# A change to a kernel

A Trainium2 kernel in raw Bass. Each change is traced through the code before it is run; then its result is given, and at the end why.

## The inputs

From the reference program:

~~~python
D_MODEL = 1024
BATCH = 1
SEQ = 512
DEPTH = 1
GRID_W = 64
CTX_LEN = 256
ATTN_HEADS = 4
ATTN_QK_DIM = 64
ATTN_V_DIM = 2 * ATTN_QK_DIM
ATTN_WIDTH = ATTN_HEADS * ATTN_V_DIM
QKV_WIDTH = 3 * ATTN_WIDTH
AXIS_DIM = ATTN_QK_DIM // 2
ROPE_THETA = 10000.0
Q_BLOCK = 128
POOL_WIDTH = D_MODEL - ATTN_WIDTH
POOL_WINDOWS = (2, 4, 8, 16)
N_POOL_GROUPS = len(POOL_WINDOWS)
POOL_GROUP = POOL_WIDTH // N_POOL_GROUPS
IN_WIDTH = QKV_WIDTH + POOL_WIDTH
N_EXPERTS = 64
TOP_K = 8
N_GROUPS = 8
TOPK_GROUPS = 4
EXPERT_DIM = 256
SHARED_DIM = 256
ROUTED_SCALE = 2.5
EXPERT_BLOCK = 256
EPS = 1e-6
kernel_name = "hybrid_diffattn_pool_moe_dit_layer"
_drawn_inputs = setup_inputs
def setup_inputs(seed: int = 0) -> dict:
    key = jax.random.key(seed)
    ks = jax.random.split(key, 32)
    f32 = jnp.float32
    L, D, E, F, FS = DEPTH, D_MODEL, N_EXPERTS, EXPERT_DIM, SHARED_DIM
    def nrm(k, shape, scale=1.0):
        return jax.random.normal(k, shape, f32) * scale
    def gain(k, shape, s=0.05):
        return 1.0 + s * jax.random.normal(k, shape, f32)
    return {
        "x": nrm(ks[0], (BATCH, SEQ, D)),
        "c": nrm(ks[1], (BATCH, D)),
        "ctx": nrm(ks[2], (BATCH, CTX_LEN, D)),
        "c_ctx": nrm(ks[3], (D,)),
        "w_ada": nrm(ks[4], (L, D, 6 * D), D ** -0.5),
        "b_ada": nrm(ks[5], (L, 6 * D), 0.01),
        "g_pre_mix": gain(ks[6], (L, D)),
        "g_post_mix": gain(ks[7], (L, D)),
        "g_pre_ffn": gain(ks[8], (L, D)),
        "g_post_ffn": gain(ks[9], (L, D)),
        "w_in": nrm(ks[10], (L, D, IN_WIDTH), D ** -0.5),
        "lambda_q1": nrm(ks[11], (L, ATTN_QK_DIM), 0.1),
        "lambda_k1": nrm(ks[12], (L, ATTN_QK_DIM), 0.1),
        "lambda_q2": nrm(ks[13], (L, ATTN_QK_DIM), 0.1),
        "lambda_k2": nrm(ks[14], (L, ATTN_QK_DIM), 0.1),
        "g_subln": gain(ks[15], (L, ATTN_V_DIM)),
        "w_pool": nrm(ks[16], (L, N_POOL_GROUPS, POOL_GROUP, POOL_GROUP), POOL_GROUP ** -0.5),
        "b_pool": nrm(ks[17], (L, POOL_WIDTH), 0.01),
        "pool_scale": gain(ks[18], (L, POOL_WIDTH), 0.1),
        "w_out": nrm(ks[19], (L, D, D), D ** -0.5),
        "w_router": nrm(ks[20], (L, D, E), D ** -0.5),
        "router_bias": nrm(ks[21], (L, E), 0.01),
        "w_e_gate": nrm(ks[22], (L, E, D, F), D ** -0.5),
        "w_e_up": nrm(ks[23], (L, E, D, F), D ** -0.5),
        "w_e_down": nrm(ks[24], (L, E, F, D), F ** -0.5),
        "w_sh_gate": nrm(ks[25], (L, D, FS), D ** -0.5),
        "w_sh_up": nrm(ks[26], (L, D, FS), D ** -0.5),
        "w_sh_down": nrm(ks[27], (L, FS, D), FS ** -0.5),
    }
def setup_inputs(seed=0):
    import zlib
    import numpy as np
    out = dict(_drawn_inputs(seed))
    spreads = {}
    factors = {}
    for name, (base, spread) in spreads.items():
        noise = np.random.default_rng([zlib.crc32(name.encode()), seed]).standard_normal(out[name].shape)
        drawn = base * np.exp(spread * noise) if base else spread * noise
        out[name] = __import__('jax').numpy.asarray(drawn.astype(out[name].dtype))
    for name, factor in factors.items():
        out[name] = (out[name] * factor).astype(out[name].dtype)
    return out
~~~

## The kernel

This version passes the check below. Parts that the changes do not touch are left out, as marked.

~~~python
from contextlib import ExitStack
import concourse.bass as bass
import numpy as np
from concourse import mybir
F32 = mybir.dt.float32
F32R = mybir.dt.float32r
I32 = mybir.dt.int32
U32 = mybir.dt.uint32
ALU = mybir.AluOpType
ACT = mybir.ActivationFunctionType
AX = mybir.AxisListType.X
P = 128
D = 1024
KD = D // P
T = 512
NT = T // P
CTX = 256
NC_ = CTX // P
KEYS = CTX + T
# ... lines 20 to 31 left out
FAR = 8192.0
NE = E + 1
SUB = 64
MAXB = 128
# ... lines 36 to 40 left out
TP = T + 2 * PAD
NB = 5
C_ID = 0
C_TRI = C_ID + P
C_ONE = C_TRI + P
C_IOTA = C_ONE + P
C_JLT = C_IOTA + IOTA
C_TOK = C_JLT + 64
C_U = C_TOK + NT
C_HALF = C_U + 1
# ... lines 51 to 57 stand in the diff
    c[:, C_ID:C_ID + P] = np.eye(P)
    f = p % 64
    freqs = (np.float32(10000.0) ** (-np.arange(0, 32, 2, dtype=np.float32) / np.float32(32))).astype(np.float32)
    t = np.arange(T)
    pos = np.where((f // 32 == 0)[:, None], (t // GRID_W)[None], (t % GRID_W)[None]).astype(np.float32)
    angle = (pos * freqs[f % 16][:, None]).astype(np.float32)
    rope = np.zeros((P, 2 * T), np.float32)
    rope[:, :T] = np.cos(angle)
    rope[:, T:] = np.sin(angle) * np.where(f % 32 < 16, -1.0, 1.0)[:, None]
    c[:, C_TRI:C_TRI + P] = p[:, None] < p[None]
# ... lines 68 to 70 left out
    for a in range(NT):
        c[:, C_TOK + a] = 2 * (a * P + p) - FAR
    c[:, C_U] = p
    c[:, C_HALF] = FAR + p // SUB
    c[:, C_LO:C_LO + P] = (p % SUB + 1)[None]
    fac = np.ones((4, 2, 8), np.float32)
    for g, w in enumerate(WINDOWS):
        for side, ts in enumerate((range(8), range(T - 8, T))):
            for i, tt in enumerate(ts):
# ... lines 80 to 85 stand in the diff
        def sb(name, shape, dt=F32):
            return ctx.enter_context(nc.sbuf_tensor(name, shape, dt))
        def sem(name):
            return ctx.enter_context(nc.semaphore(name))
        xres = sb("xres", [P, NT, D])
        cst = sb("cst", [P, NCONST])
        rows = sb("rows", [P, 4096])
        vec = sb("vec", [P, 192])
        lamtab = sb("lamtab", [P, 256])
# ... lines 95 to 101 stand in the diff
        with ExitStack() as first:
            def sb1(name, shape, dt=F32):
                return first.enter_context(nc.sbuf_tensor(name, shape, dt))
            ring = sb1("ring", [P, 24576])
            actT = sb1("actT", [P, 6144])
            heads = sb1("heads", [P, 10240])
            rope = sb1("rope", [P, 2 * T])
        assert nc.sbuf_base == base
        with ExitStack() as second:
# ... lines 111 to 113 left out
            cur_g = sb2("cur_g", [P, 2, 2, KD, P])
            cur_d = sb2("cur_d", [P, 2, FJ, D // 2])
            xg = sb2("xg", [P, 2, D // 2])
        with ExitStack() as third:
            def sb3(name, shape, dt=F32):
                return third.enter_context(nc.sbuf_tensor(name, shape, dt))
            acc = sb3("acc", [P, 2, NT, D])
            fscr = sb3("fscr", [P, D])
        psum = ctx.enter_context(nc.psum_tensor("psum", [P, 4096], F32))
        pp = [psum[:, 1024 * i:1024 * i + 1024] for i in range(4)]
        lamv = lamtab[:, 0:256].rearrange("p (i n) -> p i n", i=4)
        tab = lamtab[0:1, 0:P + 16].bitcast(I32)
        ident = cst[:, C_ID:C_ID + P]
        ones = cst[:, C_ONE:C_ONE + P]
# ... lines 128 to 135 left out
        xn = rows[:, :].rearrange("p (b k q) -> p b k q", b=4, k=KD)
        hxT = actT[:, 0:4096].rearrange("p (k t) -> p k t", k=KD)
        hcT = actT[:, 4096:6144].rearrange("p (k t) -> p k t", k=KD)
# ... lines 139 to 142 left out
        raw = rows[:, 0:1024].rearrange("p (b t) -> p b t", b=2)
        swp = rows[:, 1024:1536]
        sumA = rows[:, 1536:1536 + TP]
        sumB = rows[:, 2064:2064 + TP]
        wpool = rows[:, 3072:3584].rearrange("p (g e) -> p g e", g=4)
        e12 = [ring[:, c0:c0 + 2 * KEYS].rearrange("p (s n) -> p s n", s=2) for c0 in (6144, 7680, 20480)]
# ... lines 149 to 152 left out
        y1 = ring[:, 20480:22528].rearrange("p (b n) -> p b n", b=2)
# ... lines 154 to 156 left out
        poolT = actT[:, 0:2048].rearrange("p (g t) -> p g t", g=4)
        headT = actT[:, 2048:3072].rearrange("p (b h q) -> p b h q", b=2, h=HEADS)
        arow = rows[:, :].rearrange("p (r n) -> p r n", r=4)
        w_r = actT[:, 3072:3584].rearrange("p (k e) -> p k e", k=KD)
        sct = actT[:, 3584:3840].rearrange("p (c e) -> p c e", c=NT)
        selt = actT[:, 3840:4096].rearrange("p (c e) -> p c e", c=NT)
        m8 = actT[:, 4096:4352]
        brow = actT[:, 4352:4416]
        tnb = actT[:, 4416:4672]
        rt = actT[:, 4672:5952].rearrange("p (s n) -> p s n", s=5)
        lsum = actT[:, 5952:5984].rearrange("p (u s) -> p u s", s=2)
        rl = actT[:, 5984:6016].rearrange("p (u s) -> p u s", s=2)
        ratio = actT[:, 6016:6032]
        nmx = actT[:, 6032:6036].rearrange("p (b s) -> p b s", b=2)
        mx = actT[:, 6104:6108].rearrange("p (b s) -> p b s", b=2)
        gsub8 = actT[:, 6038:6039]
        wk = actT[:, 6040:6072]
        e8 = actT[:, 6072:6104]
        posm = actT[:, 256:512].rearrange("p (c e) -> p c e", c=NT)
        p8 = actT[:, 512:544]
        sblk = actT[:, 576:608]
        nslo = actT[:, 608:640]
        pick = [heads[:, 3072 * i:3072 * i + 1024].rearrange("p (k q) -> p k q", k=TOPK) for i in range(2)]
# ... lines 180 to 186 stand in the diff
        hmid_sh = rows[:, 2304:2560]
        hT_sh = rows[:, 2560:3072].rearrange("p (b j q) -> p b j q", b=2, j=FJ)
        sg = rows[:, 2048:2176]
        hmid = rows[:, 2304:2432]
        hTb = rows[:, 2560:2816].rearrange("p (b q) -> p b q", b=2)
# ... lines 192 to 208 left out
        hrst = vec[:, 164:168]
# ... lines 210 to 273 left out
        s_h = sem("h_ready")
# ... lines 275 to 289 left out
        s_gi = sem("gather_indices_set")
        s_si = sem("scatter_indices_set")
        s_clr = sem("first_blocks_cleared")
        s_ab = sem("slot_onehots")
        s_tm = sem("slot_table_products")
        s_idx = sem("slot_table_kept")
# ... lines 296 to 303 stand in the diff
        s_ht = sem("hidden_transposed")
        s_hte = sem("hidden_evacuated")
        s_dn = sem("down")
        s_yev = sem("down_evacuated")
        s_scat = [sem(f"scattered{i}") for i in range(2)]
# ... lines 309 to 325 left out
        def _(sp):
            wada = kp(a["w_ada"][0], KD)
            sp.dma_start(ctx_in, a["ctx"].rearrange("b (c p) d -> p (b c) d", p=P)).then_inc(s_ctx, 16)
            sp.dma_start(xres[:], a["x"].rearrange("b (c p) d -> p (b c) d", p=P)).then_inc(s_x, 16)
            for i in range(4):
                sp.dma_start(wa[i], wada[:, 2 * i:2 * i + 2, 0:2 * D]).then_inc(s_wa[i], 16)
            win = kp(a["w_in"][0], KD)
            for i, c0 in enumerate((512, 0, 1536, 1024)):
                sp.dma_start(w_in[:, :, c0:c0 + 512], win[:, :, c0:c0 + 512]).then_inc(s_win[i], 16)
# ... lines 335 to 337 left out
            sp.dma_start(part[0:1, :], a["b_ada"][0:1, 2 * D:6 * D]).then_inc(s_brow, 16)
            for k in range(KD):
                for i in range(2):
# ... lines 341 to 344 left out
                    sp.dma_start(wrow[i], wada[:, k, 2 * D + 2048 * i:2 * D + 2048 * i + 2048])\
# ... lines 346 to 348 left out
            for i, name in enumerate(("g_post_mix", "g_pre_ffn", "g_post_ffn")):
                sp.dma_start(grow[:, i, :], a[name].to_broadcast([P, D])).then_inc(s_grow, 16)
# ... lines 351 to 369 left out
            def arrived(n):
                sp.wait_ge(s_wl[n % NB], 48 * (n // NB + 1))
                sp.sem_inc(s_w, 1)
# ... lines 373 to 381 left out
            for t in range(NT):
                sp.wait_ge(s_h, t + 1)
                sp.dma_start(hbuf[t * P:(t + 1) * P, :], y1[:, t % 2, :]).then_inc(s_hst[t % 2], 16)
# ... lines 385 to 395 left out
            for n in range(NB, NE):
# ... lines 397 to 399 left out
                else:
                    if n == NB + 1:
                        sp.wait_ge(s_tab, 1)
                    sp.wait_ge(s_dn, sp.value_load(ltab[0:1, n - NB - 1:n - NB], min_val=NT + 2, max_val=MAXB + NT + 1))
# ... lines 404 to 415 left out
        def _(pool):
# ... lines 417 to 425 left out
            pool.wait_ge(s_brow, 16)
            for k in range(KD):
                pool.wait_ge(s_pmul, k + 1)
                if k:
                    pool.wait_ge(s_part[1], k)
# ... lines 431 to 443 stand in the diff
                pool.indirect_dma_start(srows[q], bass.IndirectOffsetOnAxis(sidx[:, q:q + 1].bitcast(U32), 0),
                                        ysb[:, q, :], None, bounds_check=2 * T - 1, oob_is_err=False,
                                        compute_op=ALU.add).then_inc(s_scat[q], 16)
            pool.wait_ge(s_poolout, 4)
            pool.memset(xg[:], 0.0).then_inc(s_clr, 1)
            def score_of_selected(t):
                pool.wait_ge(s_e8, t + 1)
                pool.tensor_tensor(weq[:, t], weq[:, t], sct[:, t:t + 1, :].to_broadcast([P, TOPK, E]), ALU.mult)\
# ... lines 452 to 458 left out
            pool.memset(cur_d[:, 1], 0.0).then_inc(s_clr, 1)
            pool.wait_ge(s_clr, 2)
# ... lines 461 to 467 left out
            nb = pool.value_load(ntab[0:1, 0:1], min_val=E, max_val=MAXB - 1)
# ... lines 469 to 471 left out
                    scatter(i + (q - 1), 1 - q)
            pairs = (nb + 1) // 2
            scatter(pairs * 2 - 1, 1)
            n_even = pool.snap(pairs * 16 + 16)
# ... lines 476 to 483 stand in the diff
            order = [0]
            def then(ins):
                order[0] += 1
                ins.then_inc(s_ca, 1)
                act.wait_ge(s_ca, order[0])
            act.dma_start(c2[:, 0, :], a["c"][0].rearrange("(p k) -> p k", k=KD)).then_inc(s_c, 16)
            act.dma_start(c2[:, 1, :], a["c_ctx"].rearrange("(p k) -> p k", k=KD)).then_inc(s_c, 16)
            act.dma_start(cst[:], a["consts"]).then_inc(s_cst, 16)
            act.dma_start(gcol, a["g_pre_mix"][0].rearrange("(p k) -> p k", k=KD)).then_inc(s_gb, 16)
            act.dma_start(bcol, a["b_ada"][0, 0:2 * D].rearrange("(r p k) -> p r k", r=2, k=KD)).then_inc(s_gb, 16)
            act.wait_ge(s_c, 32)
            act.activation(sc2.rearrange("p k s -> p s k"), c2, ACT.Silu).then_inc(s_silc, 1)
            for t in range(NC_ + NT):
# ... lines 497 to 500 left out
                src = ctx_in[:, t, :] if t < NC_ else xres[:, t - NC_, :]
                then(act.activation(actT[:, 0:D], src, ACT.Square, accum_out=ssq[:, t:t + 1]))
            act.wait_ge(s_cst, 16)
            act.activation(rstd, ssq, ACT.Sqrt, scale=1.0 / D, bias=cst[:, C_EPS:C_EPS + 1]).then_inc(s_sq, 1)
            def keep_turned(t):
                act.wait_ge(s_tp, t + 1)
                dst = hcT[:, :, t * P:(t + 1) * P] if t < NC_ else hxT[:, :, (t - NC_) * P:(t - NC_ + 1) * P]
                act.copy(dst, pp[t % 2][:, :].rearrange("p (k t) -> p k t", k=KD)).then_inc(s_tev, 1)
# ... lines 509 to 511 left out
            for n in (2, 3):
                last = act.copy(ada2[:, 512 * n:512 * n + 512], pp[2][32 * n:32 * n + 2, 0:512])
# ... lines 514 to 518 left out
            act.sem_inc(s_sq, 1)
            for n in range(22):
                bank = pp[(n % 4) // 2][:, 512 * (n % 2):512 * (n % 2) + 512]
                act.wait_ge(s_ip, n + 1)
                if n < 4:
                    act.copy(kT[:, n, 0:CTX], bank[:, 0:CTX]).then_inc(s_ipe, 1)
                elif n < 12:
                    if n >= 6:
                        act.wait_ge(s_rope, n - 5)
                    act.copy(raw[:, n % 2, :], bank).then_inc(s_ipe, 1)
                elif n < 16:
                    act.copy(pT[:, n - 12, :], bank).then_inc(s_ipe, 1)
                else:
                    act.copy(vv[:, n - 16, :], bank).then_inc(s_ipe, 1)
# ... lines 533 to 536 left out
            def exponentials(u, s):
# ... lines 538 to 541 left out
                c0 = 2 * KEYS * (u % 2) + KEYS * s
                act.activation(e12[u % 3][:, s, :], psum[:, c0:c0 + KEYS], ACT.Exp, bias=nmx[:, u % 2, s:s + 1],
                               scale=SCALE, accum_out=lsum[:, u, s:s + 1]).then_inc(s_exp, 1)
            def keep_probabilities(u):
# ... lines 546 to 548 left out
                act.copy(aT[:, u % 2].rearrange("p (b c) q -> p b (c q)", b=2),
# ... lines 550 to 573 left out
            act.activation(orst, ossq, ACT.Sqrt, scale=1.0 / P, bias=cst[:, C_EPS:C_EPS + 1]).then_inc(s_ors, 1)
# ... lines 575 to 580 left out
            def y_rms(t):
                act.wait_ge(s_y, t + 1)
                then(act.activation(junk, pp[t % 2], ACT.Square, accum_out=yssq[:, t:t + 1]))
                act.activation(yrst[:, t:t + 1], yssq[:, t:t + 1], ACT.Sqrt, scale=1.0 / D,
                               bias=cst[:, C_EPS:C_EPS + 1]).then_inc(s_yrs, 1)
            def h_rms(t):
                act.wait_ge(s_x1, t + 1)
                then(act.activation(junk, xres[:, t, :], ACT.Square, accum_out=hssq[:, t:t + 1]))
                act.activation(hrst[:, t:t + 1], hssq[:, t:t + 1], ACT.Sqrt, scale=1.0 / D,
                               bias=cst[:, C_EPS:C_EPS + 1]).then_inc(s_hrs, 1)
            def keep_h_turned(t):
                act.wait_ge(s_htp, t + 1)
                act.copy(hTt[t], pp[3].rearrange("p (k t) -> p k t", k=KD)).then_inc(s_hte0, 1)
# ... lines 594 to 596 left out
            def table_of(func):
                then(act.activation(vec[:, 188:189], cst[:, C_EPS:C_EPS + 1], func))
# ... lines 599 to 603 left out
            def shared_keep(n):
# ... lines 605 to 607 left out
                act.copy(hT_sh[:, n % 2], pp[1][:, 512:512 + F].rearrange("p (j q) -> p j q", j=FJ)).then_inc(s_hte, 1)
            def shared_rows(n):
                act.wait_ge(s_dn, n + 1)
                act.copy(ysh[n], pp[3 if n == 2 else 0]).then_inc(s_yev, 1)
                act.wait_ge(s_yev, n + 1)
                act.dma_start(sums[0][n * P:(n + 1) * P, :], ysh[n]).then_inc(s_sh_st, 16)
            def pick_rows(c):
# ... lines 615 to 618 left out
                if c >= 2:
                    act.wait_ge(s_tm, c - 1)
                for k in range(TOPK):
                    last = act.activation(pick[c % 2][:, k, :], cst[:, C_LO:C_LO + P], ACT.Abs,
                                          bias=nslo[:, c * TOPK + k:c * TOPK + k + 1], scale=1.0)
# ... lines 624 to 632 stand in the diff
                w0 = act.snap(((e + 1) % NB) * EW + 2 * CW)
# ... lines 634 to 640 stand in the diff
            keep_heads_turned(1)
            y_rms(0)
            h_rms(0)
            y_rms(1)
            h_rms(1)
# ... lines 646 to 663 left out
            act.wait_ge(s_h, NT)
# ... lines 665 to 675 left out
            shared_rows(1)
            pick_rows(1)
            shared_keep(2)
            pick_rows(2)
            pick_rows(3)
# ... lines 681 to 689 stand in the diff
            copy_down(0, 0)
            nb = act.value_load(ntab[0:1, 0:1], min_val=E, max_val=MAXB - 1)
            def keep_y(n, q, scattered):
                act.wait_ge(s_dn, n)
                act.wait_ge(s_scat[q], scattered)
                act.copy(ysb[:, q, :], pp[0][:, 512 * q:512 * q + 512]).then_inc(s_yev, 1)
            with act.Fori(0, nb, 2) as i:
# ... lines 697 to 703 stand in the diff
                    copy_down(i + (q + 1), 1 - q)
            pairs = (nb + 1) // 2
            keep_y(pairs * 2 + (NT + 1), 1, pairs * 16 + 16)
            scatter_index(pairs * 2 - 1, 1)
            for t in range(NT):
                act.wait_ge(s_comb, t + 1)
                then(act.activation(fscr[:], acc[:, 0, t, :], ACT.Square, accum_out=fssq[:, t:t + 1]))
                act.activation(frst[:, t:t + 1], fssq[:, t:t + 1], ACT.Sqrt, scale=1.0 / D,
                               bias=cst[:, C_EPS:C_EPS + 1]).then_inc(s_frs, 1)
        @block.tensor
        def _(pe):
# ... lines 715 to 724 left out
            def turn(t):
# ... lines 726 to 728 left out
                for k in range(KD):
                    turned = pe.transpose(pp[t % 2][:, k * P:(k + 1) * P], xn[:, t % 4, k, :], ident)
# ... lines 731 to 739 left out
            for r in range(2):
                pe.wait_ge(s_ad2d if r == 0 else s_ad2e, 1)
                row = ada2[:, r * D:(r + 1) * D].rearrange("s (q k) -> s k q", k=KD)
                for k in range(KD):
                    last = pe.transpose(pp[3][:, (r * KD + k) * 2:(r * KD + k) * 2 + 2], row[:, k, :], ident[0:2, 0:2])
            last.then_inc(s_adc, 1)
            pe.wait_ge(s_tev, NC_ + NT)
            for n in range(22):
# ... lines 748 to 752 left out
                for k in range(KD):
# ... lines 754 to 759 left out
                    elif n < 16:
                        c0 = (n - 4) * P if n < 12 else 1536 + (n - 12) * P
                        o, l, r = bank, w_in[:, k, c0:c0 + P], hxT[:, k, :]
# ... lines 763 to 783 left out
            def scores(u):
# ... lines 785 to 789 left out
                for s, c0, n in ((0, 0, 512), (1, 0, 256), (1, 256, 512), (0, 512, 256)):
                    o0 = 2 * KEYS * (u % 2) + KEYS * s + c0
                    if (s, c0) == (0, 512):
                        pe.wait_ge(s_scs, u + 1)
                    last = pe.matmul(psum[:, o0:o0 + n], qT[64 * s:64 * s + 64, h, t * P:(t + 1) * P],
                                     kT[64 * s:64 * s + 64, h, c0:c0 + n], start=True, stop=True)
                    if (s, c0) == (1, 0):
                        last.then_inc(s_scs, 1)
                last.then_inc(s_sc, 1)
            def turn_probabilities(u):
# ... lines 800 to 802 left out
                for c in (3, 4, 5, 0, 1, 2):
# ... lines 804 to 806 left out
                    last = pe.transpose(pp[3][:, o0:o0 + P], e12[u % 3][:, 0, c * P:(c + 1) * P], ident)
# ... lines 808 to 820 left out
            def turn_heads(t):
# ... lines 822 to 826 left out
                for h in range(HEADS):
                    o0 = 512 * (t % 2) + h * P
                    last = pe.transpose(pp[2][:, o0:o0 + P], oall[:, t, h, :], ident)
# ... lines 830 to 838 left out
            def turn_h(t):
                pe.wait_ge(s_h, t + 1)
                if t:
                    pe.wait_ge(s_lge, t)
# ... lines 843 to 849 stand in the diff
                    pe.wait_ge(s_wr, 16)
                pe.wait_ge(s_hte0, t + 1)
                for k in range(KD):
                    last = pe.matmul(pp[3][:, 0:E], hTt[t][:, k, :], w_r[:, k, :], start=(k == 0), stop=(k == KD - 1))
# ... lines 854 to 889 left out
            def ranks():
                pe.wait_ge(s_sel, NT)
                o = pp[3][:, 0:(NT + 1) * E].rearrange("p (c e) -> p c e", c=NT + 1)
                before = cst[:, C_TRI:C_TRI + P]
# ... lines 894 to 901 left out
            def table_rows():
                pe.wait_ge(s_bt, 1)
                pe.matmul(pp[3][0:1, 512:512 + P], btab[:, 0:1], ident, start=True, stop=True).then_inc(s_btr, 1)
            def slot_table(c):
                pe.wait_ge(s_ab, c + 1)
                pe.wait_ge(s_pick, c + 1)
                for k in range(TOPK):
                    last = pe.matmul(pp[3][:, 0:2 * MAXB], pick[c % 2][:, k, :],
# ... lines 910 to 915 stand in the diff
                pe.wait_ge(s_hte0, n + 1)
                if n >= 2:
                    pe.wait_ge(s_hm, n - 1)
                o = pp[2][:, 512 * (n % 2):512 * (n % 2) + 512].rearrange("p (s f) -> p s f", s=2)
                w = wring[:, 0:2 * CW].rearrange("p (s k f) -> p s k f", s=2, k=KD)
                for k in ks:
                    last = pe.matmul(o, hTt[n][:, k, :], w[:, :, k, :], start=(k == 0), stop=(k == KD - 1))
                if ks[-1] == KD - 1:
                    last.then_inc(s_gu, 1)
            def shared_hidden(n):
# ... lines 926 to 928 left out
                for j in range(FJ):
                    last = pe.transpose(pp[1][:, 512 + j * P:512 + (j + 1) * P], hmid_sh[:, j * P:(j + 1) * P], ident)
                last.then_inc(s_ht, 1)
            def shared_down(n):
                pe.wait_ge(s_hte, n + 1)
                if n == 2:
                    pe.wait_ge(s_idx, 1)
                elif n:
                    pe.wait_ge(s_yev, min(n, 2))
                o = pp[3 if n == 2 else 0]
                w = wring[:, 2 * CW:3 * CW].rearrange("p (j n) -> p j n", j=FJ)
                for m in range(2):
                    for j in range(FJ):
# ... lines 942 to 963 stand in the diff
                for j in range(FJ):
                    for g in range(2):
                        last = pe.matmul(pp[0][SUB * g:SUB * g + SUB, 512 * q:512 * q + 512],
                                         hTb[:, q, SUB * j:SUB * j + SUB],
                                         cur_d[:, q, j, :] if g else wring[:, bass.ds(w0 + (2 * CW + j * D), 512)],
                                         start=(j == 0), stop=(j == FJ - 1))
                last.then_inc(s_dn, 1)
            def turn_hidden(q):
                pe.transpose(pp[3][:, 512 * q:512 * q + P], hmid, ident).then_inc(s_ht, 1)
            shared_gate_up(0, range(KD))
            shared_gate_up(1, range(0, 2))
            turn_h(3)
            shared_gate_up(1, range(2, 4))
            logits(3)
            shared_gate_up(1, range(4, KD))
            shared_hidden(0)
            shared_gate_up(2, range(0, 6))
            ranks()
            shared_gate_up(2, range(6, KD))
            shared_hidden(1)
            shared_down(0)
            table_rows()
            shared_down(1)
            slot_table(0)
            shared_hidden(2)
            slot_table(1)
# ... lines 990 to 1002 stand in the diff
            with pe.Fori(0, nb, 2) as i:
                for q in range(2):
                    pe.wait_ge(s_hm, i + (q + NT))
                    turn_hidden(1 - q)
                    e, w0 = weights_of(i + q)
                    before = weights_of(i + (q - 1))[1]
                    pe.wait_ge(s_xte, i + (q + 1))
# ... lines 1010 to 1017 stand in the diff
                    down(1 - q, before)
            pairs = (nb + 1) // 2
            n_down = pe.snap(pairs * 2 + NT)
            pe.wait_ge(s_hm, n_down)
# ... lines 1022 to 1024 left out
            n_copied = pe.snap(pairs * 2)
            pe.wait_ge(s_cdn, n_copied)
            down(1, weights_of(pairs * 2 - 1)[1])
        @block.vector
        def _(dve):
            order = [0]
            def then(ins):
                order[0] += 1
                ins.then_inc(s_cd, 1)
                dve.wait_ge(s_cd, order[0])
            dve.wait_ge(s_sq, 1)
            then(dve.reciprocal(rstd, rstd))
            for t in range(NC_ + NT):
                src = ctx_in[:, t, :] if t < NC_ else xres[:, t - NC_, :]
                if t >= 4:
                    dve.wait_ge(s_tp, t - 3)
                dve.tensor_scalar(xn[:, t % 4], src.rearrange("p (q k) -> p k q", k=KD), rstd[:, t:t + 1], None,
                                  ALU.mult).then_inc(s_xn, 1)
            dve.wait_ge(s_small, 16 * NSMALL)
            for i in range(2):
                then(dve.tensor_tensor_reduce(lamv[:, 2 * i, :], lamv[:, 2 * i, :], lamv[:, 2 * i + 1, :], 1.0, 0.0,
                                              ALU.mult, ALU.add, dots[:, i:i + 1]))
# ... lines 1047 to 1052 left out
            for r in range(2):
                then(dve.tensor_tensor(modc[:, r], pp[3][:, r * 16:r * 16 + 16].rearrange("p (k s) -> p k s", s=2),
                                       bcol[:, r, :].rearrange("p (k s) -> p k s", s=1).to_broadcast([P, KD, 2]),
                                       ALU.add))
            then(dve.scalar_tensor_tensor(modc[:, 1], modc[:, 1], 1.0,
                                          gcol.rearrange("p (k s) -> p k s", s=1).to_broadcast([P, KD, 2]),
                                          ALU.add, ALU.mult))
            dve.wait_ge(s_tev, NC_ + NT)
            for s, x in ((1, hcT), (0, hxT)):
                for k in range(KD):
                    dve.tensor_scalar(x[:, k, :], x[:, k, :], modc[:, 1, k, s:s + 1], modc[:, 0, k, s:s + 1],
                                      ALU.mult, ALU.add).then_inc(s_mod, 1)
            dve.wait_ge(s_mod, 2 * KD)
            mask = [(i + 16) % 32 for i in range(32)]
            cos, sin = rope[:, 0:T], rope[:, T:2 * T]
            def add_half_row(k):
# ... lines 1069 to 1073 left out
                dve.scalar_tensor_tensor(part[:, 0:2048], wrow[0], sc2[:, k, 0:1], part[:, 0:2048],
                                         ALU.mult, ALU.add).then_inc(s_part[0], 1)
            for n in range(4, 12):
# ... lines 1077 to 1081 left out
                then(dve.tensor_tensor(dst, r, cos, ALU.mult))
                then(dve.tensor_tensor(swp, swp, sin, ALU.mult))
                then(dve.tensor_tensor(dst, dst, swp, ALU.add))
                dve.sem_inc(s_rope, 1)
                if n % 2:
                    add_half_row((n - 5) // 2)
            for g, w in enumerate(WINDOWS):
# ... lines 1089 to 1092 left out
                then(dve.tensor_copy(cur[:, PAD:PAD + T], p))
                then(dve.tensor_tensor(nxt[:, 1:], cur[:, :TP - 1], cur[:, 1:], ALU.add))
                m = 1
                while m < w // 2:
                    cur, nxt = nxt, cur
                    lo, hi = 2 * m, TP - 2 * m + 1
                    then(dve.tensor_tensor(nxt[:, lo:hi], cur[:, lo - m:hi - m], cur[:, lo + m:hi + m], ALU.add))
                    m *= 2
                cur = nxt[:, PAD:PAD + T]
                fac = cst[:, C_FAC + 16 * g:C_FAC + 16 * g + 16]
                then(dve.tensor_tensor(cur[:, 0:8], cur[:, 0:8], fac[:, 0:8], ALU.mult))
                then(dve.tensor_tensor(cur[:, T - 8:], cur[:, T - 8:], fac[:, 8:16], ALU.mult))
                then(dve.scalar_tensor_tensor(p, cur, 1.0 / w, p, ALU.mult, ALU.subtract))
                dve.sem_inc(s_pd, 1)
                add_half_row(4 + g)
            for g in range(4):
                dve.wait_ge(s_pm, g + 1)
                dve.tensor_scalar(poolT[:, g, :], pp[g // 2][:, 512 * (g % 2):512 * (g % 2) + 512],
                                  bpool[:, g:g + 1], pscale[:, g:g + 1], ALU.add, ALU.mult).then_inc(s_poolout, 1)
            dve.wait_ge(s_grow, 48)
            for cc in range(8):
                dve.wait_ge(s_adr, cc + 1)
                dst = rows[:, 512 * cc:512 * cc + 512]
                src = pp[2 + (cc % 4) // 2][:, 512 * (cc % 2):512 * (cc % 2) + 512]
                r, c0 = cc // 2, 512 * (cc % 2)
                if r == 1:
                    last = dve.tensor_copy(dst, src)
                elif r == 2:
                    last = dve.scalar_tensor_tensor(dst, src, 1.0, grow[:, 1, c0:c0 + 512], ALU.add, ALU.mult)
                else:
                    last = dve.tensor_tensor(dst, src, grow[:, 0 if r == 0 else 2, c0:c0 + 512], ALU.mult)
# ... lines 1124 to 1127 left out
            then(dve.tensor_scalar(gsub8, gsub, 1.0 - LAM_INIT, None, ALU.mult))
            ex, bi, msk, tmp, inc = (rt[:, i, :].rearrange("p (c e) -> p c e", c=NT) for i in range(5))
            def route(t):
# ... lines 1131 to 1133 left out
                then(dve.tensor_scalar(tmp[:, t, :], ex[:, t, :], 1.0, None, ALU.add))
                then(dve.reciprocal(sct[:, t, :], tmp[:, t, :]))
                then(dve.tensor_tensor(bi[:, t, :], sct[:, t, :], brow, ALU.add))
# ... lines 1137 to 1141 left out
                then(dve.tensor_tensor(gs.rearrange("p (n s) -> p n s", s=1), top[:, :, 0:1], top[:, :, 1:2], ALU.add))
# ... lines 1143 to 1148 left out
                then(dve.tensor_tensor(x, x, cst[:, C_JLT:C_JLT + 64].rearrange("p (i j) -> p i j", i=8), ALU.mult))
                then(dve.tensor_tensor(x, x, y, ALU.add))
                then(dve.tensor_reduce(place, x, AX, ALU.add))
# ... lines 1152 to 1155 left out
                dve.tensor_tensor(b3, b3, spread(keep), ALU.mult)
                then(dve.tensor_scalar(gone, keep, 1.0, 1e30, ALU.subtract, ALU.mult))
                then(dve.tensor_tensor(b3, b3, spread(gone), ALU.add))
# ... lines 1159 to 1162 left out
                dve.sem_inc(s_sel, 1)
                then(dve.tensor_tensor(msk[:, t, :], selt[:, t, :], cst[:, C_LO:C_LO + E], ALU.mult))
# ... lines 1165 to 1168 left out
            def score_maxima(u):
                c0 = 2 * KEYS * (u % 2)
# ... lines 1171 to 1173 left out
                then(dve.tensor_reduce(mx[:, u % 2], psum[:, c0:c0 + 2 * KEYS].rearrange("p (s n) -> p s n", s=2), AX, ALU.max))
                dve.tensor_scalar(nmx[:, u % 2], mx[:, u % 2], -SCALE, None, ALU.mult).then_inc(s_nmx, 1)
            def difference(u):
# ... lines 1177 to 1179 left out
                then(dve.tensor_scalar(ratio[:, u:u + 1], lsum[:, u, 0:1], rl[:, u, 1:2], lam, ALU.mult, ALU.mult))
                dve.scalar_tensor_tensor(e[:, 0, :], e[:, 1, :], ratio[:, u:u + 1], e[:, 0, :],
                                         ALU.mult, ALU.add).then_inc(s_a, 1)
            def normalise_heads(t):
                dve.tensor_tensor(oall[:, t], oall[:, t],
                                  orst[:, t * HEADS:(t + 1) * HEADS].rearrange("p (h a) -> p h a", a=1)
                                  .to_broadcast([P, HEADS, P]), ALU.mult).then_inc(s_on, 1)
            def mix_into_x(t):
                y = y1[:, t % 2, :]
# ... lines 1189 to 1191 left out
                    dve.wait_ge(s_htp, t - 1)
                then(dve.reciprocal(yrst[:, t:t + 1], yrst[:, t:t + 1]))
                then(dve.scalar_tensor_tensor(y, pp[t % 2], yrst[:, t:t + 1], arow[:, 0], ALU.mult, ALU.mult))
                dve.sem_inc(s_yk, 1)
                dve.tensor_tensor(xres[:, t, :], xres[:, t, :], y, ALU.add).then_inc(s_x1, 1)
# ... lines 1197 to 1208 stand in the diff
                    difference(k - 1)
                if k + 1 < UNITS:
                    score_maxima(k + 1)
            then(dve.memset(slot_w[:], 2 * FAR))
            dve.tensor_copy(sidx[:], slot_w[:, 0:2]).then_inc(s_si, 1)
            then(dve.tensor_copy(slot_idx[:], slot_w[:]))
# ... lines 1215 to 1219 left out
            def shared_mid(n):
# ... lines 1221 to 1223 left out
                dve.tensor_tensor(hmid_sh, sg_sh, pp[2][:, 512 * (n % 2) + F:512 * (n % 2) + 2 * F], ALU.mult)\
# ... lines 1225 to 1239 left out
            def weights_of_selected(t0, t1):
                dve.wait_ge(s_wq, t1)
                dve.tensor_reduce(wk[:, t0 * TOPK:t1 * TOPK], weq[:, t0:t1].rearrange("p c k e -> p (c k) e"), AX,
                                  ALU.add).then_inc(s_wkr, 1)
            weights_of_selected(0, NT - 1)
            nblk, cum, cnt, own, done = (actT[:, 640 + 80 * i:640 + 80 * i + E] for i in range(5))
            dve.wait_ge(s_rk, 1)
            then(dve.tensor_scalar(cnt, pp[3][:, NT * E:(NT + 1) * E], SUB / 2 - 0.5, 1.0 / SUB, ALU.add, ALU.mult))
            then(dve.tensor_scalar(cnt, cnt, MAGIC, None, ALU.add))
            then(dve.tensor_scalar(nblk, cnt, MAGIC, 1.0, ALU.subtract, ALU.max))
            then(dve.tensor_tensor_scan(cum, ones[:, 0:E], nblk, 0.0, ALU.mult, ALU.add))
            dve.tensor_scalar(done, cum, cst[:, C_U:C_U + 1], None, ALU.is_le)
            then(dve.tensor_tensor(own, cum, nblk, ALU.subtract))
            then(dve.scalar_tensor_tensor(posm, own.rearrange("p (a e) -> p a e", a=1).to_broadcast([P, NT, E]),
                                          float(SUB), pp[3][:, 0:NT * E].rearrange("p (c e) -> p c e", c=NT),
                                          ALU.mult, ALU.add))
            then(dve.scalar_tensor_tensor(posm, posm, 1.0, selt, ALU.add, ALU.mult))
# ... lines 1257 to 1259 left out
            then(dve.tensor_scalar(sblk, p8, -(SUB / 2 + 0.5), 1.0 / SUB, ALU.add, ALU.mult))
            then(dve.tensor_scalar(sblk, sblk, MAGIC, None, ALU.add))
            then(dve.tensor_scalar(sblk, sblk, MAGIC, None, ALU.subtract))
            dve.scalar_tensor_tensor(nslo, sblk, float(SUB), p8, ALU.mult, ALU.subtract).then_inc(s_slo, 1)
            weights_of_selected(NT - 1, NT)
            then(dve.tensor_reduce(btab[:, 0:1], done, AX, ALU.add))
            dve.tensor_scalar(btab[:, 0:1], btab[:, 0:1], float(E - 1), None, ALU.min).then_inc(s_bt, 1)
            dve.wait_ge(s_wkr, 2)
            then(dve.tensor_reduce(rsum, wk.rearrange("p (c k) -> p c k", c=NT), AX, ALU.add))
            then(dve.reciprocal(rsum, rsum))
            w4 = wk.rearrange("p (c k) -> p c k", c=NT)
            then(dve.scalar_tensor_tensor(w4, w4, ROUTED_SCALE, rsum.rearrange("p (c a) -> p c a", a=1)
                                          .to_broadcast([P, NT, TOPK]), ALU.mult, ALU.mult))
            def block_table():
                then(dve.tensor_scalar(ltab[0:1, :], cum[0:1, :], float(NT + 1), None, ALU.add))
                then(dve.tensor_copy(ntab[0:1, 0:1], cum[0:1, E - 1:E]))
                dve.wait_ge(s_btr, 1)
                dve.tensor_scalar(tab[0:1, 0:1], ones[0:1, 0:1], 0.0, None, ALU.mult)
                then(dve.tensor_scalar(tab[0:1, P + 1:P + 16], ones[0:1, 0:15], float(E - 1), None, ALU.mult))
                then(dve.tensor_copy(tab[0:1, 1:P + 1], pp[3][0:1, 512:512 + P]))
                dve.sem_inc(s_tab, 1)
            def onehots(c):
# ... lines 1282 to 1285 left out
                def row(c0, n):
                    return cst[:, c0:c0 + n].rearrange("p (a n) -> p a n", a=1).to_broadcast([P, TOPK, n])
                b = place2[c % 2]
                then(dve.tensor_tensor(b[:, :, 1, :], row(C_IOTA, MAXB), col(sblk, MAXB), ALU.is_equal))
                then(dve.tensor_scalar(b[:, :, 0, :], b[:, :, 1, :], cst[:, C_TOK + c:C_TOK + c + 1], None, ALU.mult))
                dve.tensor_tensor(b[:, :, 1, :], b[:, :, 1, :], col(wk, MAXB), ALU.mult).then_inc(s_ab, 1)
            onehots(0)
            shared_mid(2)
            onehots(1)
            block_table()
# ... lines 1296 to 1304 stand in the diff
                dve.wait_ge(s_w, e + 2)
# ... lines 1306 to 1318 stand in the diff
                       .then_inc(s_hm, 1)
                    dve.wait_ge(s_ht, i + (q + NT + 2))
                    dve.tensor_copy(hTb[:, q, :], pp[3][:, 512 * q:512 * q + P]).then_inc(s_hte, 1)
            def add_sums(t):
                dve.wait_ge(s_yin[t], 32)
                dve.tensor_tensor(acc[:, 0, t, :], acc[:, 0, t, :], acc[:, 1, t, :], ALU.add).then_inc(s_comb, 1)
            def finish(t):
# ... lines 1326 to 1328 left out
                then(dve.scalar_tensor_tensor(y, y, frst[:, t:t + 1], arow[:, 3], ALU.mult, ALU.mult))
                dve.tensor_tensor(y, y, xres[:, t, :], ALU.add).then_inc(s_fin, 1)
# ... lines 1331 to 1338 left out
def kernel(**inputs):
# ... lines 1340 to 1348 left out
    aps["rope"] = nc.dram_tensor("in_rope", (P, 2 * T), F32, kind="ExternalInput").ap()
    aps["consts"] = nc.dram_tensor("in_consts", (P, NCONST), F32, kind="ExternalInput").ap()
    out = nc.dram_tensor("out_y", (1, T, D), F32, kind="ExternalOutput").ap()
    hbuf = nc.dram_tensor("h_rows", (T, D), F32, kind="Internal").ap()
    sums = [nc.dram_tensor(f"expert_sums{i}", (T, D), F32, kind="Internal").ap() for i in range(2)]
    build(nc, aps, hbuf, sums, out)
    r = run(nc, [arrays], core_ids=[0])
    return r.results[0]["out_y"]
~~~

## The check

Each version is built for the chip and then run in the instruction-level simulator with its race detector on. The run must end, and the outputs must be finite and agree with the reference within bounds. A version can fail by a data race, a semaphore race, a deadlock, NaN or inf, wrong values, a read of memory that it has not written, or a refusal by the build. The simulator fills memory that was never written with NaN and refuses most reads of bytes that still belong to an earlier tile.

## Change 1, to the kernel above

~~~diff
--- before.py
+++ after.py
@@ -51,7 +51,8 @@
 C_LO = C_HALF + 1
 C_FAC = C_LO + P
 C_EPS = C_FAC + 64
-NCONST = C_EPS + 1
+C_QUART = C_EPS + 1
+NCONST = C_QUART + 1
 def constants():
     c = np.zeros((P, NCONST), np.float32)
     p = np.arange(P)
@@ -80,6 +81,7 @@
                 fac[g, side, i] = w / (min(tt + w - w // 2, T) - max(tt - w // 2, 0))
     c[:, C_FAC:C_FAC + 64] = fac.reshape(1, 64)
     c[:, C_EPS] = EPS
+    c[:, C_QUART] = 2 * FAR + p // 32
     return c, rope
 def build(nc, a, hbuf, sums, out):
     with ExitStack() as ctx:
@@ -95,7 +97,7 @@
         ntab = sb("ntab", [1, 1], I32)
         ltab = sb("ltab", [1, E], I32)
         slot_idx = sb("slot_idx", [P, 136], I32)
-        gidx = sb("gidx", [P, 2], I32)
+        gidx = sb("gidx", [P, 2, 2], I32)
         sidx = sb("sidx", [P, 2], I32)
         slot_w = sb("slot_w", [P, 136])
         base = nc.sbuf_base
@@ -180,7 +182,9 @@
         place2 = [heads[:, 3072 * i + 1024:3072 * i + 3072].rearrange("p (k v b) -> p k v b", k=TOPK, v=2)
                   for i in range(2)]
         weq = heads[:, 3072:5120].rearrange("p (c k e) -> p c k e", c=NT, k=TOPK)
-        xT = rows[:, 0:1024].rearrange("p (b k q) -> p b k q", b=2, k=4)
+        slot_g = cst[:, C_TRI:C_TRI + 2 * 136].bitcast(I32)
+        vraw = rows[:, 1024:1024 + MAXB]
+        xT = rows[:, 0:1024].rearrange("p (b k q) -> p b k q", b=2, k=KD)
         ysb = rows[:, 1024:2048].rearrange("p (b n) -> p b n", b=2)
         ysh = [h.rearrange("p k t -> p (k t)") for h in hTt]
         sg_sh = rows[:, 2048:2304]
@@ -296,8 +300,9 @@
         s_cgu = sem("gate_up_copied")
         s_cdn = sem("down_copied")
         s_gt = [sem(f"gathered{i}") for i in range(2)]
-        s_xt = sem("block_transposed")
-        s_xte = sem("block_evacuated")
+        s_xte = sem("block_transposed")
+        s_raw = sem("slot_tokens_kept")
+        s_sel2 = sem("slot_tokens_by_quarter")
         s_gu = sem("gate_up")
         s_sil = sem("block_silu")
         s_hm = sem("hidden")
@@ -431,13 +436,15 @@
                 pool.tensor_tensor(part[:, 2048:], part[:, 2048:], wrow[1], ALU.add).then_inc(s_part[1], 1)
             pool.wait_ge(s_ip, 22)
             pool.memset(zeros, 0.0).then_inc(s_zero, 1)
-            hrows = hbuf.rearrange("t (h n) -> (t h) n", h=2)
+            hrows = hbuf.rearrange("t (h n) -> (t h) n", h=4)
             srows = [x.rearrange("t (h n) -> (t h) n", h=2) for x in sums]
             def gather(b, q, set_by):
                 pool.wait_ge(s_gi, set_by)
                 pool.sem_inc(s_pgo, 1)
-                pool.indirect_dma_start(xg[:, q, :], None, hrows, bass.IndirectOffsetOnAxis(gidx[:, q:q + 1].bitcast(U32), 0),
-                                        bounds_check=2 * T - 1, oob_is_err=False).then_inc(s_gt[q], 16)
+                for s in range(2):
+                    pool.indirect_dma_start(xg[:, q, 256 * s:256 * s + 256], None, hrows,
+                                            bass.IndirectOffsetOnAxis(gidx[:, q, s:s + 1].bitcast(U32), 0),
+                                            bounds_check=4 * T - 1, oob_is_err=False).then_inc(s_gt[q], 16)
             def scatter(b, q, first=False):
                 pool.wait_ge(s_si, 1 if first else b + 3)
                 pool.sem_inc(s_pgo, 1)
@@ -476,8 +483,10 @@
             n_odd = pool.snap(pairs * 16 + 32)
             pool.wait_ge(s_scat[0], n_even)
             pool.wait_ge(s_scat[1], n_odd)
-            pool.wait_ge(s_gt[0], n_odd)
-            pool.wait_ge(s_gt[1], n_even)
+            n_g0 = pool.snap(pairs * 32 + 64)
+            n_g1 = pool.snap(pairs * 32 + 32)
+            pool.wait_ge(s_gt[0], n_g0)
+            pool.wait_ge(s_gt[1], n_g1)
             pool.sem_inc(s_routed, 1)
         @block.scalar
         def _(act):
@@ -624,9 +633,6 @@
                 then(last)
                 act.activation(pick[c % 2], pick[c % 2], ACT.Relu, bias=cst[:, C_ONE:C_ONE + 1], scale=-1.0)\
                    .then_inc(s_pick, 1)
-            def evacuate_block(n, q):
-                act.wait_ge(s_xt, n)
-                act.copy(xT[:, q], pp[1][:, 512 * q:512 * q + 512].rearrange("p (k s) -> p k s", k=4)).then_inc(s_xte, 1)
             def copy_down(b, q):
                 e = act.value_load(tab[0:1, bass.ds(b + 1, 1)], min_val=0, max_val=E - 1)
                 act.wait_ge(s_w, e + 2)
@@ -634,7 +640,8 @@
                 w = wring[:, bass.ds(w0, CW)].rearrange("p (j n) -> p j n", j=FJ)
                 act.copy(cur_d[:, q], w[:, :, D // 2:]).then_inc(s_cdn, 1)
             def gather_index(b, q):
-                act.copy(gidx[:, q:q + 1], slot_idx[:, bass.ds(b + 1, 1)]).then_inc(s_gi, 1)
+                act.wait_ge(s_xte, b - 1)
+                act.copy(gidx[:, q, :], slot_g[:, bass.ds((b + 1) * 2, 2)]).then_inc(s_gi, 1)
             def scatter_index(b, q):
                 act.copy(sidx[:, q:q + 1], slot_idx[:, bass.ds(b + 1, 1)]).then_inc(s_si, 1)
             keep_heads_turned(0)
@@ -681,9 +688,8 @@
             shared_silu(3)
             shared_rows(2)
             shared_keep(3)
-            evacuate_block(1, 0)
             shared_rows(3)
-            act.wait_ge(s_idx, 1)
+            act.wait_ge(s_idx, 2)
             gather_index(2, 0)
             act.wait_ge(s_tab, 1)
             act.wait_ge(s_tm, NT)
@@ -697,7 +703,6 @@
                 for q in range(2):
                     act.wait_ge(s_gu, i + (q + NT + 1))
                     act.activation(sg, pp[2][:, 512 * q:512 * q + P], ACT.Silu).then_inc(s_sil, 1)
-                    evacuate_block(i + (q + 2), 1 - q)
                     gather_index(i + (q + 3), 1 - q)
                     keep_y(i + (q + NT + 1), 1 - q, i * 8 + 16)
                     scatter_index(i + (q - 1), 1 - q)
@@ -843,7 +848,8 @@
                 else:
                     pe.wait_ge(s_oe, UNITS)
                 for k in range(KD):
-                    last = pe.transpose(pp[3][:, k * P:(k + 1) * P], y1[:, t % 2, k * P:(k + 1) * P], ident)
+                    last = pe.transpose(pp[3][:, k * P:(k + 1) * P],
+                                        y1[:, t % 2, k:D:KD], ident)
                 last.then_inc(s_htp, 1)
             def logits(t):
                 if t == 0:
@@ -910,6 +916,13 @@
                                      place2[c % 2][:, k].rearrange("p v b -> p (v b)"),
                                      start=(c == 0 and k == 0), stop=(c == NT - 1 and k == TOPK - 1))
                 last.then_inc(s_tm, 1)
+            def quarters():
+                pe.wait_ge(s_raw, 1)
+                for s in range(2):
+                    for c in range(4):
+                        last = pe.matmul(pp[2][32 * c:32 * c + 32, MAXB * s:MAXB * s + MAXB],
+                                         cst[:, C_ID + 32 * s:C_ID + 32 * s + 32], vraw, start=True, stop=True)
+                last.then_inc(s_sel2, 1)
             def shared_gate_up(n, ks):
                 if n == 0:
                     pe.wait_ge(s_w, 1)
@@ -942,22 +955,16 @@
                         last = pe.matmul(o[:, 512 * m:512 * m + 512], hT_sh[:, n % 2, j, :],
                                          w[:, j, 512 * m:512 * m + 512], start=(j == 0), stop=(j == FJ - 1))
                 last.then_inc(s_dn, 1)
-            def turn_block(q):
-                for k in range(4):
-                    last = pe.transpose(pp[1][:, 512 * q + k * P:512 * q + (k + 1) * P], xg[:, q, k * P:(k + 1) * P],
-                                        ident)
-                last.then_inc(s_xt, 1)
             def weights_of(b):
                 e = pe.value_load(tab[0:1, bass.ds(b + 1, 1)], min_val=0, max_val=E - 1)
                 return e, pe.snap(((e + 1) % NB) * EW)
             def gate_up(q, w0):
                 w = wring[:, bass.ds(w0, 2 * CW)].rearrange("p (u k f) -> p u k f", u=2, k=KD)
                 for k in range(KD):
-                    c0 = SUB * (k // 4)
                     for g in range(2):
                         last = pe.matmul(pp[2][SUB * g:SUB * g + SUB, 512 * q:512 * q + 2 * P]
                                          .rearrange("p (u f) -> p u f", u=2),
-                                         xT[:, q, k % 4, c0:c0 + SUB], cur_g[:, q, :, k, :] if g else w[:, :, k, 0:P],
+                                         xT[:, q, k, :], cur_g[:, q, :, k, :] if g else w[:, :, k, 0:P],
                                          start=(k == 0), stop=(k == KD - 1))
                 last.then_inc(s_gu, 1)
             def down(q, w0):
@@ -990,13 +997,13 @@
             slot_table(2)
             shared_gate_up(3, range(0, 4))
             slot_table(3)
-            shared_gate_up(3, range(4, KD))
+            shared_gate_up(3, range(4, 6))
+            quarters()
+            shared_gate_up(3, range(6, KD))
             shared_down(2)
             shared_hidden(3)
+            shared_down(3)
             pe.wait_ge(s_clr, 2)
-            pe.wait_ge(s_gt[0], 16)
-            turn_block(0)
-            shared_down(3)
             pe.wait_ge(s_tab, 1)
             nb = pe.value_load(ntab[0:1, 0:1], min_val=E, max_val=MAXB - 1)
             pe.wait_ge(s_yev, NT - 1)
@@ -1010,8 +1017,6 @@
                     pe.wait_ge(s_w, e + 2)
                     pe.wait_ge(s_cgu, i + (q + 1))
                     gate_up(q, w0)
-                    pe.wait_ge(s_gt[1 - q], i * 8 + 16 * (q + 1))
-                    turn_block(1 - q)
                     pe.wait_ge(s_hte, i + (q + NT))
                     pe.wait_ge(s_yev, i + (q + NT))
                     pe.wait_ge(s_cdn, i + (q + 1))
@@ -1197,12 +1202,9 @@
             def expert_input(t):
                 dve.wait_ge(s_hrs, t + 1)
                 then(dve.reciprocal(hrst[:, t:t + 1], hrst[:, t:t + 1]))
-                perm = y1[:, t % 2, :].rearrange("p (k q) -> p k q", k=KD)
-                then(dve.scalar_tensor_tensor(perm, xres[:, t, :].rearrange("p (q k) -> p k q", k=KD),
-                                              hrst[:, t:t + 1], arow[:, 2].rearrange("p (q k) -> p k q", k=KD),
-                                              ALU.mult, ALU.mult))
-                dve.tensor_tensor(perm, perm, arow[:, 1].rearrange("p (q k) -> p k q", k=KD), ALU.add)\
-                   .then_inc(s_h, 1)
+                h = y1[:, t % 2, :]
+                then(dve.scalar_tensor_tensor(h, xres[:, t, :], hrst[:, t:t + 1], arow[:, 2], ALU.mult, ALU.mult))
+                dve.tensor_tensor(h, h, arow[:, 1], ALU.add).then_inc(s_h, 1)
             score_maxima(0)
             for k in range(UNITS + 1):
                 if k >= 1:
@@ -1296,9 +1298,17 @@
             onehots(2)
             onehots(3)
             dve.wait_ge(s_tm, NT)
-            dve.tensor_scalar(gidx[:], pp[3][:, 0:2], cst[:, C_HALF:C_HALF + 1], None, ALU.add).then_inc(s_gi, 1)
-            then(dve.tensor_scalar(slot_idx[:, 1:1 + MAXB], pp[3][:, 0:MAXB], cst[:, C_HALF:C_HALF + 1], None, ALU.add))
+            dve.tensor_copy(vraw, pp[3][:, 0:MAXB]).then_inc(s_raw, 1)
+            dve.tensor_scalar(slot_idx[:, 1:1 + MAXB], pp[3][:, 0:MAXB], cst[:, C_HALF:C_HALF + 1], None, ALU.add)
             then(dve.tensor_copy(slot_w[:, 0:MAXB], pp[3][:, MAXB:2 * MAXB]))
+            dve.sem_inc(s_idx, 1)
+            dve.wait_ge(s_sel2, 1)
+            tok = pp[2][:, 0:2 * MAXB].rearrange("p (s b) -> p b s", s=2)
+            dve.tensor_scalar(gidx[:], tok[:, 0:2, :], 2.0, cst[:, C_QUART:C_QUART + 1], ALU.mult, ALU.add)\
+               .then_inc(s_gi, 1)
+            dve.tensor_scalar(slot_g[:, 2 + 2 * MAXB:2 * 136], vraw[:, 0:14], 0.0, 4 * FAR, ALU.mult, ALU.add)
+            then(dve.tensor_scalar(slot_g[:, 2:2 + 2 * MAXB].rearrange("p (b s) -> p b s", s=2), tok, 2.0,
+                                   cst[:, C_QUART:C_QUART + 1], ALU.mult, ALU.add))
             dve.sem_inc(s_idx, 1)
             def copy_gate_up(b, q):
                 e = dve.value_load(tab[0:1, bass.ds(b + 1, 1)], min_val=0, max_val=E - 1)
@@ -1306,13 +1316,20 @@
                 w0 = dve.snap(((e + 1) % NB) * EW)
                 w = wring[:, bass.ds(w0, 2 * CW)].rearrange("p (u k f) -> p u k f", u=2, k=KD)
                 dve.tensor_copy(cur_g[:, q], w[:, :, :, P:]).then_inc(s_cgu, 1)
+            def turn_block(q, gathered):
+                dve.wait_ge(s_gt[q], gathered)
+                dve.transpose(xT[:, q].rearrange("p k (s r) -> p s k r", s=2),
+                              xg[:, q, :].rearrange("p (s r k) -> p s k r", s=2, k=KD)).then_inc(s_xte, 1)
             copy_gate_up(0, 0)
             shared_mid(3)
+            dve.wait_ge(s_clr, 1)
+            turn_block(0, 32)
             nb = dve.value_load(ntab[0:1, 0:1], min_val=E, max_val=MAXB - 1)
             with dve.Fori(0, nb, 2) as i:
                 for q in range(2):
                     dve.wait_ge(s_gu, i + (q + NT))
                     copy_gate_up(i + (q + 1), 1 - q)
+                    turn_block(1 - q, i * 16 + 32 * (q + 1))
                     dve.wait_ge(s_sil, i + (q + NT + 1))
                     dve.scalar_tensor_tensor(hmid, sg, slot_w[:, bass.ds(i + q, 1)],
                                              pp[2][:, 512 * q + P:512 * q + 2 * P], ALU.mult, ALU.mult)\
~~~

### Trace

1. The hunks in diff order:
 - `C_QUART` adds a column to `cst`, holding `2 * FAR + p // 32`.
 - `gidx` grows to [P, 2, 2].
 - `slot_g` is an I32 view of `cst` columns 128:400. `vraw` is rows 1024:1152. `xT` becomes b=2, k=8, q=64.
 - `s_xt` goes; `s_raw` and `s_sel2` come.
 - `hrows` has quarter rows, and two gathers per block raise `s_gt[q]` by 32.
 - Pool's final counts become `n_g0` and `n_g1`.
 - Act loses `evacuate_block`; `gather_index` waits on `s_xte`, and `s_idx` is awaited at 2.
 - `turn_h` reads with stride KD.
 - PE gains `quarters` (pp[2], bank 4) and loses `turn_block`; `gate_up` reads the new `xT`.
 - DVE writes h unpermuted, builds `vraw`, `gidx` and `slot_g`, and transposes blocks itself.

2. Layout of h. Element `y1[t, 8q+k]` now holds feature 8q+k. `y1[:, t % 2, k:D:KD]` has 128 elements, features k, k+8 and so on, so partition q of `hTt` chunk k holds feature 8q+k. The old permuted tile gave the same. `arow[1]` and `arow[2]` were read through "(q k)" views of natural rows, so natural reads match. The first write is wrapped in `then` before the in-place add. Closed.

3. Does the table still name the right rows? `pp[3][:, 0:MAXB]` holds 2·tok − 8192 for slot p%64, or 0 when empty. In `quarters`, `cst[:, C_ID + 32 * s:...]` selects row 32s+m, so out[32c+m, 128s+b] = vraw[32s+m, b]. Times 2 plus 16384 + c gives 4·tok + c. An empty slot gives 16384 + c, above `4 * T - 1` = 2047, and is skipped. All values are small integers, exact in fp32. In `tok`, "(s b) -> p b s" puts blocks 0 and 1 into `gidx[:, b, s]`. Closed.

4. Transpose. Partition 32c+j of `xg` at 256s+8r+k holds feature 256c+8r+k of slot 32s+j. The 32×32 block for (s, k) exchanges j and r inside quadrant c. It lands at `xT[32c+r, k, 32s+j]`, feature 8(32c+r)+k, which is what `gate_up` needs in `xT[:, q, k, :]`. Both views are [P, 2, 8, 32]: three free dims, input steps 256, 1, 8 and output steps 32, 64, 1. The Trainium skill's Vector engine page says DVE transposes independent 32×32 blocks, SBUF to SBUF. It does not say whether 4-byte elements or stepped patterns are allowed; that leaves some risk of a refusal.

5. Bank 4. Does `quarters` overwrite live data? Bank 4 last held shared gate/up 2. PE waits `s_raw`, raised by a DVE copy that stands after `shared_mid(2)`, which consumes Act's silu of that bank. Gate/up 3, left open around `quarters`, is in bank 5. The skill's PSUM page confines a `first_mm` clear to its own bank and quadrants, so that accumulation survives. The eight matmuls each use start and stop, and clearing bits leaves the data of s=0 intact. Outputs start at partitions 0, 32, 64, 96, legal column tiles. The next bank 4 writer is `gate_up(0, ...)`, behind `s_xte` ≥ 1, which DVE raises after reading `tok`. Closed.

6. Bank 6. `shared_down(2)` waits `s_idx` ≥ 1, raised after the `then` on `slot_w`, with the `vraw` and `slot_idx` reads earlier in the strict DVE queue. DVE then waits `s_sel2`. PE reaches `quarters` needing only `s_raw`, so there is no cycle.

7. `slot_g` over constants. Columns 128:400 cover TRI, ONE and the first 16 of IOTA. `ranks` precedes `quarters` on PE. Act's `C_ONE` bias in `pick_rows(3)` finishes before `s_pick` 4, needed for `s_tm` 4. DVE's IOTA and `ones` reads in the onehots and `block_table` come earlier. The identity at 0:128 is untouched, and `C_EPS` and `C_LO` lie beyond. Writes cover view columns 2:258 and 258:272. Reads start at 6 for block 2. With nb=127, pairs=64, the last block is 130, columns 262:264. Inside and written; the tail is 32768, out of bounds for the gather as intended.

8. `vraw` lies in `ysb[:, 0]`. Can an initial scatter read those bytes while DVE writes them? `keep_y` at i=0 needs 16 on each `s_scat`, so two initial scatters exist, in lines left out. The old PE needed `s_gt[0]` ≥ 16 before `shared_down(3)`, so any scatter ordered behind all the shared stores had to follow gather 0. Gather 0 follows `s_gi`, hence `vraw`. If they stand before it instead, their order is not shown. Their indices are all out of bounds. No fault can be claimed; some risk remains. The normal write of `ysb[:, 0]` waits `s_dn` ≥ 6, after PE's read, and Act has passed `s_idx` ≥ 2, after DVE's tail read.

9. Loop counts. Before the loop, `turn_block(0, 32)` makes `s_xte` 1. Act's `gather_index(2, 0)` waits 1, so gather 0 has read `gidx[:, 0]` and `xg[:, 0]` is free.
 - i=0, q=0: DVE waits `s_gt[1]` ≥ 32 (block 1), `s_xte` 2. Act waits 2 for block 3's index.
 - i=0, q=1: DVE waits `s_gu` ≥ 5, so block 0 has used `xT[:, 0]`, then `s_gt[0]` ≥ 64 (block 2), `s_xte` 3. Act waits 3.
 - i=2, q=0: `s_gt[1]` ≥ 64 (block 3), `s_xte` 4.
 - Last trip: Act waits 2·pairs+1, and DVE has raised 1+2·pairs.
 Both gathers' increments are demanded in full, so sharing one semaphore is harmless. Is there a wait cycle? Act issues silu before its `s_xte` wait, and DVE turns before waiting for silu; neither order blocks the other.

10. Removed waits. Act's old `s_xt` wait implied `s_clr` ≥ 2 through PE; now `s_xte` ≥ 1 implies gather 0, behind Pool's `s_clr` 2. The old totals pairs+2 and pairs+1 gathers become pairs·32+64 and pairs·32+32. Skipped rows of `xg` are zero from the memset or finite leftovers. `xT[:, 0]` overlies `arow[0]`, last used by DVE's own mix.

11. Legality and neighbours. The tail write of `slot_g` has no semaphore, but the next DVE operation's `then` stands before `s_idx`. The pointer add of `C_QUART` starts at partition 0 and its tensor input is one PSUM operand. `act.copy` of two int32 values below 2^24 is exact. `gidx` and `cst` grow by 12 bytes; no sum is needed.

12. The forecast is a pass. The riskiest access is DVE's transpose into `xT`, closed for ordering by the `s_gu` wait at i + q + NT and for layout by step 4. Remaining doubts, in order: the builder's view of the stepped fp32 transpose, then the unseen initial scatters against `vraw`.

Verdict before the run: it passes the check (chance of passing: 78 in 100).

### Result

The version passed the check. It also gave the right result on a Trainium2 chip.

## Why change 1 passed

A near version failed with a data race:

~~~text
RaceCondition: Single-core race (core 0)
WRITE(actT) without proper synchronization with prior op WRITE(wring) that updates expert_loaded4 to 16, but this WRITE only waited on expert_loaded4 >= 0. The prior op is SDMA packets on HWDGE queue of SP (qSPDynamicHW) engines 0,1,2,3,4,5,6,7,8,9,10,11,12,13,14,15 (#51 on engine 0).
Prior Instruction I-139 :  SP DMACopy wait:S[slot_table_products]>=4 out=[dt.float32@wring_set+24576:[[30720, 128], [1, 2048]]] in=[dt.float32@in_w_e_gate_set+786432:[[2048, 128], [1, 2048]]] queue=qSPDynamicHW mode=Copy oob_is_err=True cce_op=AluOpType.bypass single_packet=False ant_dge_precooked=True  update:S[expert_loaded4]+=16
[cut]
~~~

From that version to this one:

~~~diff
--- before.py
+++ after.py
@@ -184,5 +184,5 @@
         weq = heads[:, 3072:5120].rearrange("p (c k e) -> p c k e", c=NT, k=TOPK)
         slot_g = cst[:, C_TRI:C_TRI + 2 * 136].bitcast(I32)
-        vraw = actT[:, 1040:1040 + MAXB]
+        vraw = rows[:, 1024:1024 + MAXB]
         xT = rows[:, 0:1024].rearrange("p (b k q) -> p b k q", b=2, k=KD)
         ysb = rows[:, 1024:2048].rearrange("p (b n) -> p b n", b=2)
~~~

The easiest place to break was the home of `vraw`. The DVE writes it straight after `dve.wait_ge(s_tm, NT)`, the moment at which the slot-4 weight load is also released. The line that keeps it right is `vraw = rows[:, 1024:1024 + MAXB]`.

The near version used `actT[:, 1040:1040 + MAXB]`. Its message gives the prior write: the SP DMA of `in_w_e_gate_set`, 2048 columns at `wring_set+24576`, waiting only for `slot_table_products` >= 4. The later `WRITE(actT)` waited for `expert_loaded4` >= 0. `ring` holds 24576 columns and `actT` follows it, so wring column 24576 is likely `actT` column 0. `vraw` at 1040:1168 then lies inside the loaded 2048. The writer is likely `dve.tensor_copy(vraw, pp[3][:, 0:MAXB])`. Both sides wait for the same count, and nothing orders one against the other. The rule comes from the message: a write to bytes that an earlier DMA writes needs proper synchronization with that DMA, and here it had none.

`rows` is allocated outside the reused phases, so the weight ring does not reach it. Its columns 1024:1152 are the first 128 of the 512 columns of `ysb[:, 0]`, whose first `keep_y` waits for `s_dn` >= 6. PE issues that `down` after `quarters`, and Act has already passed `s_idx` >= 2. The DVE's own reads of `arow[1]` come earlier in its queue.

The trace in hindsight. The forecast was right. Step 8 decided it as far as `vraw` goes: it found the overlap with `ysb[:, 0]` and closed the `keep_y` write with `s_dn` >= 6. It did not compare that home with the weight ring over `actT`, the hazard shown by the near run.

Step 6 holds. `shared_gate_up(3, ...)` also waits for `s_hte0` >= 4 and `s_hm` >= 2, but PE passed both waits in `shared_gate_up(3, range(0, 4))`, before `slot_table(3)` raised `s_tm` to 4. Once the DVE is past that count, only `s_raw` is new, and there is no cycle.

The other counts recompute.

Step 8 rested on left-out lines for the initial scatters; the run reports no race there. Step 4 left open the fp32 stepped `dve.transpose`; the build accepts it and the chip result is right.

To carry over. When a change adds scratch inside a buffer whose bytes a later phase reuses, check which DMA is released by the same semaphore count that releases the scratch write, and whether its destination columns cover the scratch.
